# A change to a kernel

A Trainium2 kernel in raw Bass. Each change is traced through the code before it is run; then its result is given, and at the end why.

## The inputs

From the reference program:

~~~python
D_MODEL = 1024
BATCH = 1
SEQ = 512
DEPTH = 1
CHUNK = 64
MEM_LEN = 256
MIX_DIM = D_MODEL
GLA_HEADS = 4
GLA_DV = MIX_DIM // 2 // GLA_HEADS
GLA_DK = GLA_DV // 2
GLA_GATE_RANK = 16
GLA_TAU = 16.0
SB_HEADS = 8
SB_HD = MIX_DIM // 2 // SB_HEADS
SB_BLOCK = 128
MEM_HEADS = 4
MEM_HD = D_MODEL // MEM_HEADS
N_EXPERTS = 32
TOP_K = 4
D_EXPERT = D_MODEL
SWIGLU_LIMIT = 7.0
SWIGLU_ALPHA = 1.702
EXPERT_BLOCK = 128
EPS = 1e-5
Q_G = GLA_HEADS * GLA_DK
V_G = GLA_HEADS * GLA_DV
SB_W = SB_HEADS * SB_HD
IN_SPLITS = (Q_G, Q_G, V_G, GLA_GATE_RANK, V_G, SB_W, SB_W, SB_W)
IN_DIM = sum(IN_SPLITS)
IN_OFFSETS = tuple(int(v) for v in np.cumsum(IN_SPLITS)[:-1])
kernel_name = "hybrid_gla_stickbreak_moe_block"
_drawn_inputs = setup_inputs
def setup_inputs(seed: int = 0) -> dict:
    key = jax.random.key(seed)
    ks = jax.random.split(key, 24)
    def nrm(k, shape, scale):
        return jax.random.normal(k, shape, jnp.float32) * scale
    def gain(k, shape):
        return 1.0 + 0.05 * jax.random.normal(k, shape, jnp.float32)
    L = DEPTH
    return {
        'x': nrm(ks[0], (BATCH, SEQ, D_MODEL), 1.0),
        'mem': nrm(ks[1], (BATCH, MEM_LEN, D_MODEL), 1.0),
        'g_mix': gain(ks[2], (L, D_MODEL)),
        'w_in': nrm(ks[3], (L, D_MODEL, IN_DIM), D_MODEL ** -0.5),
        'w_gla_gate': nrm(ks[4], (L, GLA_GATE_RANK, Q_G), GLA_GATE_RANK ** -0.5),
        'b_gla_gate': nrm(ks[5], (L, Q_G), 0.5),
        'g_gla_head': gain(ks[6], (L, GLA_DV)),
        'w_out': nrm(ks[7], (L, MIX_DIM, D_MODEL), MIX_DIM ** -0.5),
        'g_mem_q': gain(ks[8], (L, D_MODEL)),
        'g_mem_kv': gain(ks[9], (L, D_MODEL)),
        'w_mq': nrm(ks[10], (L, D_MODEL, MEM_HEADS * MEM_HD), D_MODEL ** -0.5),
        'w_mk': nrm(ks[11], (L, D_MODEL, MEM_HEADS * MEM_HD), D_MODEL ** -0.5),
        'w_mv': nrm(ks[12], (L, D_MODEL, MEM_HEADS * MEM_HD), D_MODEL ** -0.5),
        'w_mo': nrm(ks[13], (L, MEM_HEADS * MEM_HD, D_MODEL), (MEM_HEADS * MEM_HD) ** -0.5),
        'g_ffn': gain(ks[14], (L, D_MODEL)),
        'w_router': nrm(ks[15], (L, D_MODEL, N_EXPERTS), D_MODEL ** -0.5),
        'b_router': nrm(ks[16], (L, N_EXPERTS), 0.01),
        'w_gu': nrm(ks[17], (L, N_EXPERTS, D_MODEL, 2 * D_EXPERT), D_MODEL ** -0.5),
        'b_gu': nrm(ks[18], (L, N_EXPERTS, 2 * D_EXPERT), 0.02),
        'w_down': nrm(ks[19], (L, N_EXPERTS, D_EXPERT, D_MODEL), D_EXPERT ** -0.5),
        'b_down': nrm(ks[20], (L, N_EXPERTS, D_MODEL), 0.02),
        'g_final': gain(ks[21], (D_MODEL,)),
    }
def setup_inputs(seed=0):
    import zlib
    import numpy as np
    out = dict(_drawn_inputs(seed))
    spreads = {}
    factors = {'b_gu': 5.846, 'b_down': 6.682}
    for name, (base, spread) in spreads.items():
        noise = np.random.default_rng([zlib.crc32(name.encode()), seed]).standard_normal(out[name].shape)
        drawn = base * np.exp(spread * noise) if base else spread * noise
        out[name] = __import__('jax').numpy.asarray(drawn.astype(out[name].dtype))
    for name, factor in factors.items():
        out[name] = (out[name] * factor).astype(out[name].dtype)
    return out
~~~

## The kernel

This version passes the check below. Parts that the changes do not touch are left out, as marked.

~~~python
from contextlib import ExitStack
import numpy as np
import concourse.bass as bass
from concourse import mybir
F32 = mybir.dt.float32
F32R = mybir.dt.float32r
I32 = mybir.dt.int32
U32 = mybir.dt.uint32
ALU = mybir.AluOpType
ACT = mybir.ActivationFunctionType
AX = mybir.AxisListType
P = 128
T = 512
TT = T // P
D = 1024
KT = D // P
M = 256
MT_ = M // P
# ... lines 19 to 23 left out
MEM_HEADS = 4
# ... lines 25 to 44 left out
        self.names, self.bank, self.taker, self.before = [], {}, {}, {}
        self.last, self.next = {}, 0
    def add(self, name, taker, pool=tuple(range(8))):
        b = pool[self.next % len(pool)]
        self.next += 1
        self.before[name] = self.last.get(b)
        self.last[b] = name
        self.names.append(name)
        self.bank[name], self.taker[name] = b, taker
# ... lines 54 to 74 left out
ATTEND = [("pT", 0), ("pT", 1), ("oc", 0), ("pT", 2), ("pT", 3), ("oc", 1), ("oc", 2), ("oc", 3)]
LAST_ORDER = [(0, 0), (1, 0), (0, 1), (1, 1), (2, 0), (2, 1), (3, 0), (3, 1)]
FINAL = [(0, 0, D), (1, 0, D), (2, 0, D), (3, 0, 512), (3, 512, D)]
def plan_banks():
    plan = Banks()
    for j in range(4):
        plan.add(("qs", j), "dve")
    for j in range(4):
        plan.add(("ks", j), "dve")
    for i in range(TT):
        plan.add(("vs", i), "act" if i % 2 else "dve", pool=(6, 7))
    for p in range(PAIRS):
        for part in (0, 1):
            for g in (BETWEEN if 2 * p + part == 5 else []) + FILL[2 * p + part]:
                plan.add(g, "act" if g in ACT_FILL else "dve", pool=(6, 7))
        plan.add(("av", p), "dve", pool=(6, 7))
    for f in range(4):
        plan.add(("gT", f), "dve", pool=(6, 7))
    for i in range(TT):
        plan.add(("y1", i, 0), "dve", pool=tuple(range(4)))
    for kk in range(4):
        plan.add(("mT", kk), "dve")
# ... lines 97 to 116 stand in the diff
            if part[0] == "h3":
                for u in range(2):
                    plan.add(("h3", part[1], u), "act" if u or part[1] == 3 else "dve", pool=most)
            elif part[0] != "tb":
                plan.add(part, "dve", pool=most)
    plan.add(("table",), "dve", pool=(7,))
    plan.add(("count",), "dve", pool=(1,))
    plan.add(("tgate",), "dve", pool=(6,))
    plan.add(("gatesT",), "dve", pool=(7,))
    return plan
SB_SEG = [(0, 0, 0), (1, 0, 512), (2, 0, 896), (2, 256, 1152)]
SB_COLS = 1280
def build(nc, x, mem, g_mix, w_in, w_gla_gate, b_gla_gate, g_gla_head, w_out, g_mem_q, g_mem_kv,
          w_mq, w_mk, w_mv, w_mo, g_ffn, w_router, b_router, w_gu, b_gu, w_down, b_down, g_final,
          x_t, w_q, gain_cols, b_gu_t, out):
    plan = plan_banks()
    rows_dram = nc.dram_tensor("rows_scratch", [T, D], F32).ap()
    acc_dram = nc.dram_tensor("acc_scratch", [T + PADS, D], F32).ap()
    with ExitStack() as ctx:
        def sb(name, shape, dt=F32):
            return ctx.enter_context(nc.sbuf_tensor(name, shape, dt))
        def sem(name):
            return ctx.enter_context(nc.semaphore(name))
        ring = sb("ring", [P, 6, 4096])
        scratch = ring[:, 4:6, :].rearrange("p a b -> p (a b)")
# ... lines 142 to 147 stand in the diff
        mix_at = nc.sbuf_base
        MIX = sb("MIX", [P, KT, T])
        v_at = nc.sbuf_base
        VSb = sb("VSb", [P, 2048])
        vg_at = nc.sbuf_base
        VGb = sb("VGb", [P, 2048])
        RGb = sb("RGb", [P, 2048])
        STb = sb("STb", [P, 2048])
        q_at = nc.sbuf_base
        QGb = sb("QGb", [P, 1024])
        KDb = sb("KDb", [P, 1024])
        tab_at = nc.sbuf_base
        w_glr_r = sb("w_glr_split", [P, KT, 32], F32R)
        ident = sb("ident", [P, P])
        tri_at = nc.sbuf_base
# ... lines 163 to 165 left out
        before = sb("before", [P, P])
# ... lines 167 to 176 left out
        xn = A[:, :].rearrange("p (i d) -> p i d", i=TT)
        xT = A[:, :].rearrange("p (k t) -> p k t", k=KT)
        rstd_row = STb[:, 0:T]
        w_glr = MIX[:, 5, 0:KT * 16].rearrange("p (k c) -> p k c", k=KT)
        qsT = A[:, 0:2048].rearrange("p (j t) -> p j t", j=4)
        ksT = A[:, 2048:4096].rearrange("p (j t) -> p j t", j=4)
        vs = VSb[:, :].rearrange("p (i c) -> p i c", i=TT)
        sb_w = [scratch[:, 2560 * b:2560 * b + SB_COLS] for b in range(2)]
        sb_sp = [scratch[:, 2560 * b + SB_COLS:2560 * b + 2 * SB_COLS] for b in range(2)]
        kg = scratch[:, 5120:5120 + 1024].rearrange("p (i c) -> p i c", i=TT)
        log_a = scratch[:, 6208:6208 + 1024].rearrange("p (i c) -> p i c", i=TT)
        silu_t = [scratch[:, a:a + 512] for a in (7232, 5120)]
        glrT = KDb[0:33, 0:512]
        kd = KDb[:, :].rearrange("p (i c) -> p i c", i=TT)
        vg = VGb[:, :].rearrange("p (i c) -> p i c", i=TT)
        og = VGb[:, :].rearrange("p (i h d) -> p i h d", i=TT, h=4)
        rg = RGb[:, :].rearrange("p (i c) -> p i c", i=TT)
        qg = QGb[:, :].rearrange("p (j t) -> p j t", j=2)
        state = STb[:, :].rearrange("p (c j d) -> p c j d", c=N_CHUNKS, j=2)
# ... lines 196 to 206 stand in the diff
        logits = QGb[:, 320:448].rearrange("p (i e) -> p i e", i=TT)
        top_v = QGb[:, 448:480].rearrange("p (i k) -> p i k", i=TT)
        top_i = QGb[:, 480:512].rearrange("p (i k) -> p i k", i=TT)
# ... lines 210 to 223 left out
        h3T = [RGb[:, 1024 * b:1024 * b + 1024].rearrange("p (k t) -> p k t", k=KT) for b in range(2)]
        pick_rhs = STb[:, 0:16 * 3 * E].rearrange("p (n c) -> p n c", n=16)
        onehot = pick_rhs[:, :, 0:E]
        in_slot = [a[:, 384 * b:384 * b + K * C].rearrange("p (n c) -> p n c", n=K)
                   for a in (VSb, RGb) for b in range(2)]
# ... lines 229 to 254 left out
        oh_over = RGb[:, 1536:2048].rearrange("p (n e) -> p n e", n=16)
        over_slot = RGb[:, 0:16 * C].rearrange("p (n c) -> p n c", n=16)
        acc_f = KDb[0:C, COLS:2 * COLS]
        extra_row = KDb[0:C - CS, 2 * COLS:3 * COLS].bitcast(I32)
        src_row = KDb[0:C, 3 * COLS:4 * COLS].bitcast(I32)
        item_expert = KDb[:, 320:320 + MAX_ITEMS].bitcast(I32)
        item_col = KDb[:, 384:384 + MAX_ITEMS].bitcast(I32)
        pairs_less_1_i = KDb[:, 448:449].bitcast(I32)
        gather_idx = KDb[0:C, 449:450].bitcast(I32)
        scatter_idx = KDb[0:C - CS, 450:451].bitcast(I32)
        col_row = [KDb[:, 600 + 4 * n:604 + 4 * n] for n in range(2)]
        gate_col, tok_col, extra_gate = [[a[:, n:n + 1] for a in col_row] for n in range(3)]
        bias_col = [KDb[:, 456 + 16 * n:472 + 16 * n] for n in range(2)]
        iota_c = KDb[:, 488:488 + C]
        bonus = KDb[:, 568:600]
# ... lines 270 to 274 left out
        over_rhs = fl[:, 2 * KT * CP:2 * KT * CP + 16 * 3 * MORE].rearrange("p (n c) -> p n c", n=16)
        gl_rows = [A[:, 0:1536], VGb[:, 0:1536]]
        gate_t = [A[:, 1536:2304], RGb[:, 0:768]]
# ... lines 278 to 284 stand in the diff
        ring_r = nc.alloc_sbuf_tensor_at("ring_split", [P, 6, 4096], F32R, offset=ring_at)
        scratch_r = ring_r[:, 4:6, :].rearrange("p a b -> p (a b)")
        sb_hi = [scratch_r[:, 2560 * b:2560 * b + SB_COLS] for b in range(2)]
        sb_lo = [scratch_r[:, 2560 * b + SB_COLS:2560 * b + 2 * SB_COLS] for b in range(2)]
        neg_tri_r = nc.alloc_sbuf_tensor_at("neg_tri_r", [P, P], F32R, offset=tri_at)
        neg_ones_r = nc.alloc_sbuf_tensor_at("neg_ones_r", [P, P], F32R, offset=tri_at + P * 4)
        H_hi = nc.alloc_sbuf_tensor_at("H_hi", [P, KT, T], F32R, offset=h_at)
        H_lo = nc.alloc_sbuf_tensor_at("H_lo", [P, KT, T], F32R, offset=x_at)
# ... lines 293 to 298 stand in the diff
                                for name, at in (("y_hi", v_at), ("y_lo", v_at + 4096),
                                                 ("slot_tok", mix_at + 4 * 1536))]
        psum = ctx.enter_context(nc.psum_tensor("psum", [P, 8, 512], F32))
        def bank(name):
            return psum[:, plan.bank[name], :]
# ... lines 304 to 328 left out
        s_full = sem("psum_bank_filled")
        s_act_took = sem("bank_emptied_by_act")
# ... lines 331 to 348 left out
        s_kd = sem("decayed_keys_ready")
        s_rgexp = sem("silu_exp_ready")
        s_rgd = sem("silu_gate_ready")
# ... lines 352 to 357 stand in the diff
        s_accinit = sem("extra_sums_zeroed")
        s_zero = sem("zero_rows_built")
        s_x2b = sem("residual_with_bias_ready")
# ... lines 361 to 413 left out
        def wait_filled(eng, name):
            eng.wait_ge(s_full, plan.filled(name))
        def wait_emptied(eng, name):
            eng.wait_ge(s_act_took if plan.taker[name] == "act" else s_dve_took, plan.emptied(name))
# ... lines 418 to 484 left out
        def _(sp):
            for part in range(4):
                ks = slice(2 * part, 2 * part + 2)
                sp.dma_start(xT[:, ks, :], x_t[:, ks, :]).then_inc(s_xT[part], 16)
                sp.dma_start(slot(0)[:, ks, :], w_q[:, ks, :]).then_inc(s_q[part] if part < 3 else s_w[0], 16)
            for n, (s, src, after) in enumerate(LOADS):
# ... lines 491 to 498 left out
                if n == 1:
                    for u in range(2):
                        ks = slice(4 * u, 4 * u + 4)
                        sp.dma_start(slot(s)[:, ks, :], src[:, ks, :]).then_inc(s_w[s] if u else s_khalf, 16)
# ... lines 503 to 518 left out
            for i in range(TT):
                sp.dma_start(acc_dram[i * P:(i + 1) * P, :], no_sums).then_inc(s_accinit, 16)
# ... lines 521 to 534 left out
            sp.dma_start(g_fin, g_final.rearrange("(a d) -> a d", a=1).broadcast_to([P, D])).then_inc(s_gfin, 16)
# ... lines 536 to 568 left out
        def _(pe):
            mm = nc.tensor.matmul
# ... lines 571 to 611 left out
            for part in range(4):
                ks = (2 * part, 2 * part + 1)
# ... lines 614 to 808 left out
            for kk in range(4):
                b = begin(("mT", kk))
                for u in range(2):
                    for mi in range(MT_):
# ... lines 813 to 821 left out
            for c in range(4):
                name = ("mk0", "mk1")[c // 2]
                wait_split(name)
                b = begin(("km", c))
# ... lines 826 to 831 left out
            for mi in range(MT_):
                for half in range(2):
                    name = ("mv0", "mv1")[half]
                    wait_split(name)
                    b = begin(("vm", mi, half))
# ... lines 837 to 839 left out
            for j in range(8):
                name = ("mq0", "mq1")[j // 4]
                wait_split(name)
                b = begin(("qm", j))
# ... lines 844 to 862 stand in the diff
                    for mt in range(MT_):
                        b = begin(("pT", h, mt))
                        for i in range(TT):
                            last = nc.tensor.transpose(b[:, i * P:(i + 1) * P],
# ... lines 867 to 880 stand in the diff
                    mm(psum[:, 2, 0:P], lhsT=ones[:, :], rhs=ident[:, :], start=True, stop=True)
            def route_transpose(i):
                pe.wait_ge(s_res, TT + i + 1)
# ... lines 884 to 889 left out
            def route_logits(i):
# ... lines 891 to 893 left out
                for u in range(2):
                    wait_emptied(pe, ("h3", i, u))
                    for k in range(4 * u, 4 * u + 4):
                        last = mm(b[:, 0:E], lhsT=h3T[i % 2][:, k, :], rhs=w_rt[:, k, :], start=k == 0,
                                  stop=k == KT - 1)
                done(last)
            def route_ranks(i):
                b = begin(("rk", i))
                if i > 0:
                    pe.wait_ge(s_upto, i)
                    mm(b[:, 0:E], lhsT=ones[:, :], rhs=picks_upto[:, i - 1, :], start=True, stop=False)
# ... lines 905 to 908 left out
                done(mm(b[:, 0:E], lhsT=before[:, :], rhs=picks[:, i, :], start=i == 0, stop=True))
            def route_table(i):
# ... lines 911 to 914 left out
                for k in range(K):
                    last = mm(b[0:C, 0:2 * E], lhsT=in_slot[i][:, k, :], rhs=pick_rhs[:, K * i + k, 0:2 * E],
# ... lines 917 to 919 left out
            def route_gates():
                b = begin(("tgate",))
                for i in range(TT):
# ... lines 923 to 925 left out
                    for k in range(K):
                        last = mm(b[0:C, 0:E], lhsT=in_slot[i][:, k, :], rhs=pick_rhs[:, K * i + k, 2 * E:3 * E],
# ... lines 928 to 1165 left out
        def _(act):
# ... lines 1167 to 1170 left out
            def took(name, ins):
                assert plan.taker[name] == "act"
                ch_took[0] += 1
                assert plan.emptied(name) == ch_took[0], name
                ins.then_inc(s_act_took, 1)
# ... lines 1176 to 1179 left out
            def norm_rows(base, col):
                for i in range(TT):
# ... lines 1182 to 1184 left out
                    go(xn[:, i, :], X[:, i, :], ACT.Copy,
                       scale=rstd[:, col + i:col + i + 1]).then_inc(s_xn, 1)
# ... lines 1187 to 1189 left out
            def split_hi(name, u):
# ... lines 1191 to 1194 left out
                go(chunk_part(name, 0)[:, 4 * u:4 * u + 4, :], slot(s)[:, 4 * u:4 * u + 4, :],
                   ACT.Copy).then_inc(s_chi, 1)
# ... lines 1197 to 1200 left out
            for part in range(4):
                act.wait_ge(s_xT[part], 16)
                for k in (2 * part, 2 * part + 1):
                    go(H_hi[:, k, :], xT[:, k, :], ACT.Copy, scale=gcols[:, k:k + 1]).then_inc(s_ahi, 1)
                wait_q(act, part)
                ks = slice(2 * part, 2 * part + 2)
# ... lines 1207 to 1214 left out
            power_half(rstd[:, 0:TT], ssq[:, 0:TT], D).then_inc(s_r0, 1)
            act.wait_ge(s_small, 64)
            go(w_glr_r[:, :, 0:16], w_glr[:, :, :], ACT.Copy).then_inc(s_ahi, 1)
# ... lines 1218 to 1224 left out
            def gate_log():
# ... lines 1226 to 1228 left out
                go(KDb[:, :], KDb[:, :], ACT.Ln, bias=one_col[:, :]).then_inc(s_gzln, 1)
# ... lines 1230 to 1239 left out
            def rg_sigmoid(i):
# ... lines 1241 to 1248 left out
                go(t, t, ACT.Exp, scale=-1.0).then_inc(s_rgexp, 1)
            def og_rstd(tp):
# ... lines 1251 to 1260 left out
                go(rstd[:, cs], rstd[:, cs], ACT.Exp, scale=-0.5).then_inc(s_ogr, 1)
            def gT_hi(f):
                wait_filled(act, ("gT", f))
                go(H_hi[:, f, :], bank(("gT", f)), ACT.Copy, scale=gcols[:, 4 * KT:4 * KT + 1]).then_inc(s_ahi, 1)
# ... lines 1265 to 1273 left out
            def sb_split_hi(h):
                act.wait_ge(s_sbspm, h + 1)
                go(sb_hi[h % 2], sb_sp[h % 2], ACT.Copy).then_inc(s_sbhi, 1)
# ... lines 1277 to 1283 left out
            def mix_hi(f):
                wait_filled(act, ("rg", 3))
                wait_emptied(act, ("av", f - 4))
                go(H_hi[:, f, :], MIX[:, f, :], ACT.Copy).then_inc(s_ahi, 1)
# ... lines 1288 to 1326 left out
            for mi in range(MT_):
                ch.link(go(mem_junk, mem_rows[:, mi, :], ACT.Square, accum_out=ssq[:, 12 + mi:13 + mi]))
            ch.link(power_half(rstd[:, 12:14], ssq[:, 12:14], D))
            for mi in range(MT_):
                ins = go(mem_rows[:, mi, :], mem_rows[:, mi, :], ACT.Copy, scale=rstd[:, 12 + mi:13 + mi])
                if mi == 0:
                    ch.inc(ins)
            ins.then_inc(s_memn, 1)
            def res1(i):
# ... lines 1336 to 1343 stand in the diff
            for k in range(KT):
                wait_filled(act, ("mT", k // 2))
                go(mT_hi[:, k, :], bank(("mT", k // 2))[:, (k % 2) * 256:(k % 2) * 256 + 256], ACT.Copy,
                   scale=gcols[:, 2 * KT + k:2 * KT + k + 1]).then_inc(s_ahi, 1)
# ... lines 1348 to 1355 stand in the diff
                wait_filled(act, ("vm", mi, 1))
                took(("vm", mi, 1), go(vm[:, mi, 512:1024], bank(("vm", mi, 1)), ACT.Copy))
            wait_filled(act, ("mT", 3))
            for k in range(KT):
                wait_filled(act, ("h2T", k))
                go(H_hi[:, k, :], bank(("h2T", k)), ACT.Copy, scale=gcols[:, KT + k:KT + k + 1])\
                    .then_inc(s_ahi, 1)
# ... lines 1363 to 1371 stand in the diff
                for i in range(TT):
                    act.wait_ge(s_smax, TT * hp + i + 1)
                    b = bank(("sc", i, hp))
                    for u in range(2):
                        h = 2 * hp + u
                        c = 4 * i + h
                        ins = go(probs[:, i, h, :], b[:, u * 256:(u + 1) * 256], ACT.Exp,
                                 bias=neg_max[:, c:c + 1], accum_out=row_sum[:, c:c + 1])
                        if u == 0:
                            ch.inc(ins)
# ... lines 1382 to 1389 stand in the diff
                for dt in range(2):
                    wait_filled(act, ("oc", h, dt))
                    go(H_hi[:, 2 * h + dt, :], bank(("oc", h, dt)), ACT.Copy).then_inc(s_ahi, 1)
            def rstd_3(i):
                act.wait_ge(s_res, TT + i + 1)
                ch.link(go(xn[:, i, :], X[:, i, :], ACT.Square, accum_out=ssq[:, 8 + i:9 + i]))
                power_half(rstd[:, 8 + i:9 + i], ssq[:, 8 + i:9 + i], D).then_inc(s_r3, 1)
            def rows_3(i):
                act.wait_ge(s_r3, i + 1)
                go(xn[:, i, :], X[:, i, :], ACT.Copy, scale=rstd[:, 8 + i:9 + i]).then_inc(s_xn, 1)
            def h3_out(i, u=1):
# ... lines 1401 to 1403 left out
                took(("h3", i, u), go(h3T[i % 2][:, 4 * u:4 * u + 4, :].rearrange("p k t -> p (k t)"),
                                      bank(("h3", i, u)), ACT.Copy))
# ... lines 1406 to 1428 left out
            def rows_copy(t, b, big):
                act.wait_ge(s_gused, 4 * t + 4)
                ins = go(gl_rows[b][:, 0:1024].rearrange("p (a b) -> p a b", a=2), psum[:, BANK[b]:BANK[b] + 2, :], ACT.Copy)
                if big:
                    ins = go(gl_rows[b][:, 1024:1536], psum[:, BANK[b] + 2, :], ACT.Copy)
                ins.then_inc(s_srow, 1)
            def sigmoid(t, b, big):
                act.wait_ge(s_sgmin, t + 1)
                n = KT * (CP if big else CS)
                go(sig_t[b][:, 0:n], gate_t[b][:, 0:n], ACT.Sigmoid, scale=ALPHA).then_inc(s_ssig, 1)
# ... lines 1439 to 1466 left out
            for half in range(2):
                at = slice((1 - half) * CS, (2 - half) * CS)
                go(y_hi[at, half, :], psum[at, 2, :], ACT.Copy, scale=gate_col[1][at, :]).then_inc(s_yhi, 1)
            nc.scalar.preload_act_table_set("natural_log_exp_and_others")
            for i in range(TT):
                act.wait_ge(s_xfin, (3, 4, 6, 8)[i])
                ch.link(go(xn[:, i, :], X[:, i, :], ACT.Square, accum_out=ssq[:, i:i + 1]))
                power_half(rstd[:, i:i + 1], ssq[:, i:i + 1], D).then_inc(s_fss, 1)
        @block.vector
        def _(dve):
# ... lines 1477 to 1479 left out
            def took(name, ins):
                assert plan.taker[name] == "dve"
                n_took[0] += 1
                assert plan.emptied(name) == n_took[0], name
                ins.then_inc(s_dve_took, 1)
            def copy_out(name, dst, scale=None):
                wait_filled(dve, name)
                if scale is None:
                    took(name, v.tensor_copy(dst, bank(name)))
                else:
                    took(name, v.tensor_scalar(dst, bank(name), scale, None, ALU.mult))
            def split_lo(name, u):
# ... lines 1492 to 1494 left out
                ks = slice(4 * u, 4 * u + 4)
# ... lines 1496 to 1498 left out
            def split_chunk_lo(name):
                split_lo(name, 0)
                split_lo(name, 1)
# ... lines 1502 to 1505 left out
            for part in range(4):
                ks = slice(2 * part, 2 * part + 2)
# ... lines 1508 to 1517 left out
            v.tensor_copy(rstd_row, bank(("ks", 3))).then_inc(s_rrow, 1)
# ... lines 1519 to 1526 left out
            v.tensor_tensor(w_glr_r[:, :, 16:32], w_glr[:, :, :], w_glr_r[:, :, 0:16].bitcast(F32),
                            ALU.subtract).then_inc(s_alo, 1)
# ... lines 1529 to 1545 left out
            def gla_gate(tp):
                dve.wait_ge(s_ogr, tp + 1)
                dve.wait_ge(s_rgd, 2 * tp + 2)
                for i in (2 * tp, 2 * tp + 1):
                    for h in range(4):
                        c = 16 + 4 * i + h
                        ins = v.scalar_tensor_tensor(og[:, i, h, :], og[:, i, h, :], rstd[:, c:c + 1],
# ... lines 1553 to 1556 left out
            def decay_keys():
                for j in range(2):
                    wait_emptied(dve, ("gs", j))
                for i in range(2):
                    ins = v.tensor_tensor(kd[:, 2 * i:2 * i + 2, :], kd[:, 2 * i:2 * i + 2, :],
# ... lines 1562 to 1565 left out
            def rg_gate(i):
                dve.wait_ge(s_rgexp, i + 1)
                v.tensor_tensor(rg[:, i, :], rg[:, i, :], silu_t[i % 2], ALU.mult).then_inc(s_rgd, 1)
            def fill(g):
# ... lines 1570 to 1595 left out
                elif kind == "U":
                    u = g[1]
                    prev = ("U", u - 1)
                    for step in range(4):
# ... lines 1600 to 1604 left out
                        else:
                            for j in range(2):
                                ins = v.scalar_tensor_tensor(
# ... lines 1608 to 1622 left out
            def log_decay():
                la = log_a.rearrange("p i c -> p (i c)")
                dve.wait_ge(s_gzln, 1)
                v.scalar_tensor_tensor(la, la, 0.0, KDb[:, :], ALU.min, ALU.subtract).then_inc(s_loga, 1)
            def mix_lo(f):
                dve.wait_ge(s_ahi, hi_count(("mix", f)))
                v.tensor_tensor(MIX_lo[:, f, :], MIX[:, f, :], H_hi[:, f, :].bitcast(F32),
                                ALU.subtract).then_inc(s_alo, 1)
# ... lines 1631 to 1661 left out
            split_chunk_lo("rg")
# ... lines 1663 to 1698 left out
            split_chunk_lo("out1")
            def add_residual(stage, i, half):
# ... lines 1701 to 1703 left out
                took((stage, i, half), v.tensor_tensor(X[:, i, o:o + 512], X[:, i, o:o + 512],
                                                       bank((stage, i, half)), ALU.add))
                if half == 1:
# ... lines 1707 to 1713 stand in the diff
            for kk in range(4):
                wait_filled(dve, ("mT", kk))
                dve.wait_ge(s_ahi, hi_count(("mT", 2 * kk + 1)))
# ... lines 1717 to 1721 left out
                        ch.inc(ins)
                took(("mT", kk), ins)
            for i in range(TT):
# ... lines 1725 to 1732 stand in the diff
            copy_out(("vm", 1, 0), vm[:, 1, 0:512])
            for k in range(KT):
                wait_filled(dve, ("h2T", k))
# ... lines 1736 to 1744 stand in the diff
                ch.link(v.reciprocal(row_sum[:, c:c + 2], row_sum[:, c:c + 2]))
                v.tensor_tensor(probs[:, i, 2 * hp:2 * hp + 2, :], probs[:, i, 2 * hp:2 * hp + 2, :],
                                row_sum[:, c:c + 2].unsqueeze(2).broadcast_to([P, 2, M]),
                                ALU.mult).then_inc(s_prob, 1)
            def score_max(i, hp):
                wait_filled(dve, ("sc", i, hp))
                c = 4 * i + 2 * hp
                v.reduce_max(neg_max[:, c:c + 2], bank(("sc", i, hp)).rearrange("p (a b) -> p a b", a=2), AX.X,
                             negate=True).then_inc(s_smax, 1)
            groups = [(i, hp) for hp in range(2) for i in range(TT)]
            for n in range(2 * TT):
                score_max(*groups[n])
                if n > 0:
                    normalize(*groups[n - 1])
# ... lines 1759 to 1765 stand in the diff
                for dt in range(2):
                    wait_filled(dve, ("oc", h, dt))
                    took(("oc", h, dt), rest(MIX_lo[:, 2 * h + dt, :], bank(("oc", h, dt)), 1.0,
                                             H_hi[:, 2 * h + dt, :], ("oc", h, dt)))
            dve.wait_ge(s_route_w, 32)
            v.tensor_tensor(w_rt, w_rt, gcols[:, 3 * KT:4 * KT].unsqueeze(2).broadcast_to([P, KT, E]), ALU.mult)\
                .then_inc(s_wrt, 1)
            def h3_out(i):
# ... lines 1774 to 1776 left out
                took(("h3", i, 0), v.tensor_copy(h3T[i % 2][:, 0:4, :].rearrange("p k t -> p (k t)"),
# ... lines 1778 to 1780 left out
            def choose(i):
                tile = slice(K * i, K * i + K)
                wait_filled(dve, ("lg", i))
                dve.wait_ge(s_r3, i + 1)
                took(("lg", i), v.scalar_tensor_tensor(logits[:, i, :], bank(("lg", i))[:, 0:E],
                                                       rstd[:, 8 + i:9 + i], b_rt, ALU.mult, ALU.add))
# ... lines 1787 to 1789 left out
                v.tensor_single_scalar(neg_v0[:, i:i + 1], top_v[:, i, 0:1], -1.0, ALU.mult).then_inc(s_negv, 1)
# ... lines 1791 to 1804 left out
                ch.inc(v.tensor_scalar(pick_rhs[:, tile, E:2 * E], onehot[:, tile, :], tok_less[:, i:i + 1], None,
                                       ALU.mult))
            def weigh(i):
                tile = slice(K * i, K * i + K)
                dve.wait_ge(s_gexp, i + 1)
                ch.link(v.reciprocal(gsum[:, i:i + 1], gsum[:, i:i + 1]))
                ch.link(v.tensor_scalar(gate4[:, i, :], gate4[:, i, :], gsum[:, i:i + 1], None, ALU.mult))
                ch.inc(v.tensor_tensor(pick_rhs[:, tile, 2 * E:3 * E], onehot[:, tile, :],
                                       over_picks(gate4[:, i, :], E), ALU.mult))
# ... lines 1814 to 1973 left out
            def xT_out(t, b, big):
# ... lines 1975 to 1978 left out
                if big:
                    for u in range(2):
                        ins = v.tensor_tensor(xs[b][:, 4 * u:4 * u + 4, 0:C],
                                              psum[:, BANK[b] + u, 0:4 * C].rearrange("p (k c) -> p k c", k=4),
                                              gains[:, 4 * u:4 * u + 4, :].broadcast_to([P, 4, C]), ALU.mult)
                else:
                    ins = v.tensor_tensor(xs[b][:, :, 0:CS], psum[:, BANK[b], :].rearrange("p (k c) -> p k c", k=KT),
# ... lines 1986 to 1994 left out
            def add_bias(b, u, to, big):
                bias = bias_col[b][:, 8 * u:8 * u + 8].rearrange("p (h b) -> p b h", h=2).unsqueeze(3)
                ins = v.tensor_tensor(to[:, 0:512].rearrange("p (b h c) -> p b h c", b=4, h=2),
                                      psum[:, BANK[b] + u, :].rearrange("p (b h c) -> p b h c", b=4, h=2),
                                      bias.broadcast_to([P, 4, 2, CS]), ALU.add)
                if big:
                    turned = psum[:, BANK[b] + 2, :].rearrange("p (b u h c) -> p u b h c", b=4, u=2, h=2)
                    for half in range(2):
                        ins = v.tensor_tensor(to[:, 512:768].rearrange("p (b h c) -> p h b c", b=4, h=2)[:, half, :, :],
# ... lines 2004 to 2006 left out
            def activate(st, t, b, big):
# ... lines 2008 to 2020 left out
                v.scalar_tensor_tensor(gate, lin, 1.0, gate, ALU.add, ALU.mult).then_inc(s_sact, 1)
# ... lines 2022 to 2027 left out
            def y_out(t, b, big, bank=5, extra=2):
# ... lines 2029 to 2039 left out
                for h in range(2):
                    at = slice(h * CS, h * CS + CS)
                    half = h if b == 0 else 1 - h
                    ins = v.scalar_tensor_tensor(y_lo[at, half, :], psum[at, bank, :], gate_col[b][at, :],
# ... lines 2044 to 2117 left out
            for half in range(2):
                dve.wait_ge(s_yhi, t + 2 + half)
                at = slice((1 - half) * CS, (2 - half) * CS)
                v.scalar_tensor_tensor(y_lo[at, half, :], psum[at, 2, :], gate_col[1][at, :],
                                       y_hi[at, half, :].bitcast(F32), ALU.mult, ALU.subtract).then_inc(s_ylo, 1)
# ... lines 2123 to 2129 left out
            def final_rows(n):
                i, a, b = FINAL[n]
                dve.wait_ge(s_fss, i + 1)
                v.scalar_tensor_tensor(xn[:, i, a:b], X[:, i, a:b], rstd[:, i:i + 1], g_fin[:, a:b], ALU.mult,
                                       ALU.mult).then_inc(s_fout, 1)
# ... lines 2135 to 2143 left out
        def _(pool):
# ... lines 2145 to 2156 left out
            def keep(tile, cmp, cm, step, base=0):
                ch.inc(g.affine_select(out=tile, in_=tile, compare_op=cmp, fill=0.0, base=base,
                                       pattern=[[step, P]], channel_multiplier=cm))
# ... lines 2160 to 2185 left out
                for h in (2 * p + 2, 2 * p + 3):
                    if h < SB_HEADS:
                        mask_softplus(h)
# ... lines 2189 to 2194 stand in the diff
            ch.inc(g.iota(iota_o, pattern=[[1, 32]], base=0, channel_multiplier=0, **imp))
            ch.inc(g.iota(iota_c, pattern=[[1, C]], base=0, channel_multiplier=0, **imp))
            ch.inc(g.iota(tok_less, pattern=[[P, TT]], base=-T, channel_multiplier=1, **imp))
            ch.inc(g.iota(pad_row, pattern=[[0, 1]], base=T, channel_multiplier=1, **imp))
# ... lines 2199 to 2205 left out
            def first_gather(t):
                if t > 0:
                    pool.wait_ge(s_xt, t)
                g.indirect_dma_start(out=x_rows, out_offset=None, in_=rows_dram[:, :],
                                     in_offset=bass.IndirectOffsetOnAxis(src_row[:, t:t + 1], 0),
                                     bounds_check=T - 1, oob_is_err=False)\
                    .then_inc(s_xrow, 16)
            def rows_in(t, col, slots):
# ... lines 2214 to 2217 left out
                g.indirect_dma_start(out=x_rows[0:slots, :], out_offset=None, in_=rows_dram[:, :],
                                     in_offset=bass.IndirectOffsetOnAxis(gather_idx[0:slots, :], 0),
                                     bounds_check=T - 1, oob_is_err=False)\
                    .then_inc(s_xrow, 16)
            def rows_add(n, col):
                pool.wait_ge(s_yrow, n + 1)
                g.tensor_copy(scatter_idx, extra_row[:, bass.ds(col, 1)]).then_inc(s_sidx, 1)
                pool.wait_ge(s_accinit, 16 * TT)
# ... lines 2226 to 2239 left out
            g.iota(iota_tok, pattern=[[1, T]], base=0, channel_multiplier=0, **imp).then_inc(s_toki, 1)
# ... lines 2241 to 2280 left out
~~~

## The check

Each version is built for the chip and then run in the instruction-level simulator with its race detector on. The run must end, and the outputs must be finite and agree with the reference within bounds. A version can fail by a data race, a semaphore race, a deadlock, NaN or inf, wrong values, a read of memory that it has not written, or a refusal by the build. The simulator fills memory that was never written with NaN and refuses most reads of bytes that still belong to an earlier tile.

## Change 1, to the kernel above

~~~diff
--- before.py
+++ after.py
@@ -97,20 +97,20 @@
     for i in range(TT):
         plan.add(("y1", i, 1), "dve")
     for c in range(4):
-        plan.add(("km", c), "act" if c % 2 else "dve")
+        plan.add(("km", c), "dve")
     for mi in range(MT_):
         for half in range(2):
             plan.add(("vm", mi, half), "act" if half else "dve")
     for k in range(KT):
         plan.add(("h2T", k), "dve")
     for j in range(8):
-        plan.add(("qm", j), "act" if j % 2 else "dve")
+        plan.add(("qm", j), "dve")
     for hp in range(2):
         for i in range(TT):
             plan.add(("sc", i, hp), "act")
     for step in ATTEND:
         for part in range(2):
-            plan.add(step + (part,), "act" if step[0] == "pT" and part else "dve")
+            plan.add(step + (part,), "dve")
     most = tuple(range(7))
     for step in ROUTE:
         for part in step[3:] + (step[:3],):
@@ -142,6 +142,7 @@
         x_at = nc.sbuf_base
         ring_at = x_at - 4 * 6 * 4096
         X = sb("X", [P, TT, D])
+        a_at = nc.sbuf_base
         A = sb("A", [P, 4096])
         h_at = nc.sbuf_base
         H = sb("H", [P, KT, T])
@@ -196,11 +197,8 @@
         gla_junk = MIX[:, 0, 0:P]
         mem_rows = VSb[:, :].rearrange("p (i d) -> p i d", i=MT_)
         mem_junk = STb[:, 0:D]
-        kmT = RGb[:, :].rearrange("p (k m) -> p k m", k=KT)
         vm = STb[:, :].rearrange("p (i d) -> p i d", i=MT_)
-        qmT = A[:, :].rearrange("p (j t) -> p j t", j=8)
         probs = scratch[:, 0:4096].rearrange("p (i h m) -> p i h m", i=TT, h=MEM_HEADS)
-        probsT = scratch[:, 4096:8192].rearrange("p (h m t) -> p h m t", h=MEM_HEADS, m=MT_)
         neg_max = QGb[:, 0:16]
         row_sum = QGb[:, 16:32]
         w_rt = QGb[:, 32:32 + KT * E].rearrange("p (k e) -> p k e", k=KT)
@@ -278,7 +276,7 @@
         lin_t = [A[:, 2304:3072], RGb[:, 768:1536]]
         sig_t = [A[:, 3072:3840], STb[:, 0:768]]
         iota_tok = VGb[:, 1536:2048]
-        no_sums = VGb[:, 0:D]
+        no_sums = KDb[:, 0:D]
         sums_at_end = [gu_half for s in (4, 5) for gu_half in (ring[:, s, 0:D], ring[:, s, 2 * D:3 * D])]
         bias_gates = STb[:, 1536:2048]
         bias_rhs = H[:, 6:8, :].rearrange("p a b -> p (a b)")
@@ -293,6 +291,14 @@
         MIX_lo = nc.alloc_sbuf_tensor_at("MIX_lo", [P, KT, T], F32R, offset=mix_at)
         x_first = nc.alloc_sbuf_tensor_at("x_first", [P, TT, D], F32, offset=vg_at)
         mT_hi = nc.alloc_sbuf_tensor_at("mT_hi", [P, KT, M], F32R, offset=vg_at)
+        qm_hi = nc.alloc_sbuf_tensor_at("qm_hi", [P, KT, T], F32R, offset=a_at)
+        qm_lo = scratch_r[:, 4096:8192].rearrange("p (j t) -> p j t", j=KT)
+        km_hi = nc.alloc_sbuf_tensor_at("km_hi", [P, KT, M], F32R, offset=vg_at + 8192)
+        km_lo = nc.alloc_sbuf_tensor_at("km_lo", [P, KT, M], F32R, offset=v_at)
+        vm_hi = nc.alloc_sbuf_tensor_at("vm_hi", [P, MT_, D], F32R, offset=vg_at)
+        vm_lo = nc.alloc_sbuf_tensor_at("vm_lo", [P, MT_, D], F32R, offset=vg_at + 16384)
+        pT_hi = scratch_r[:, 4096:8192].rearrange("p (h m t) -> p h m t", h=MEM_HEADS, m=MT_)
+        pT_lo = nc.alloc_sbuf_tensor_at("pT_lo", [P, MEM_HEADS, MT_, T], F32R, offset=a_at)
         mT_lo = nc.alloc_sbuf_tensor_at("mT_lo", [P, KT, M], F32R, offset=q_at)
         tab = nc.alloc_sbuf_tensor_at("slot_table", [P, COLS, 4], F32, offset=tab_at)
         y_hi, y_lo, slot_tok = [nc.alloc_sbuf_tensor_at(name, [P, 2, 512], F32R, offset=at)
@@ -352,6 +358,11 @@
         s_ogr = sem("gla_rstd_ready")
         s_og = sem("gla_rows_ready")
         s_memn = sem("mem_rows_normed")
+        s_kmhi = sem("mem_keys_hi_ready")
+        s_vmhi = sem("mem_values_hi_ready")
+        s_vmlo = sem("mem_values_lo_ready")
+        s_qmhi = sem("mem_queries_hi_ready")
+        s_pthi = sem("turned_probs_hi_ready")
         s_smax = sem("score_max_ready")
         s_prob = sem("probs_normalized")
         s_rowsout = sem("rows_stored")
@@ -844,19 +855,21 @@
                 done(contract_split(b, lambda lo, k: chunk_part(name, lo)[:, k, (j % 4) * P:(j % 4 + 1) * P],
                                     lambda lo, k: (MIX_lo if lo else H_hi)[:, k, :],
                                     before_k=lambda n, k: wait_emptied(pe, ("h2T", k))))
-            for name in (("qm", 6), ("qm", 7), ("km", 2), ("km", 3)):
-                wait_emptied(pe, name)
+            wait_emptied(pe, ("km", 3))
             for hp in range(2):
+                wait_emptied(pe, ("qm", 4 * hp + 3))
                 for i in range(TT):
                     b = begin(("sc", i, hp))
                     for u in range(2):
-                        h = 2 * hp + u
                         for dt in range(2):
-                            last = mm(b[:, u * 256:(u + 1) * 256], lhsT=qmT[:, 2 * h + dt, i * P:(i + 1) * P],
-                                      rhs=kmT[:, 2 * h + dt, :], start=dt == 0, stop=dt == 1)
+                            j = 4 * hp + 2 * u + dt
+                            for n, (lo_q, lo_k) in enumerate(((0, 0), (0, 1), (1, 0))):
+                                last = mm(b[:, u * 256:(u + 1) * 256],
+                                          lhsT=(qm_lo if lo_q else qm_hi)[:, j, i * P:(i + 1) * P],
+                                          rhs=(km_lo if lo_k else km_hi)[:, j, :],
+                                          start=dt == 0 and n == 0, stop=dt == 1 and n == 2)
                     done(last)
-            for name in (("vm", 1, 0), ("vm", 1, 1)):
-                wait_emptied(pe, name)
+            pe.wait_ge(s_vmlo, 1)
             for stage, h in ATTEND:
                 if stage == "pT":
                     pe.wait_ge(s_prob, TT * (h // 2 + 1))
@@ -867,14 +880,17 @@
                                                        probs[:, i, h, mt * P:(mt + 1) * P], ident[:, :])
                         done(last)
                 else:
-                    for mt in range(MT_):
-                        wait_emptied(pe, ("pT", h, mt))
+                    pe.wait_ge(s_pthi, 2 * h + 2)
                     for dt in range(2):
                         b = begin(("oc", h, dt))
-                        for mt in range(MT_):
-                            o = h * 256 + dt * P
-                            last = mm(b, lhsT=vm[:, mt, o:o + P], rhs=probsT[:, h, mt, :],
-                                      start=mt == 0, stop=mt == 1)
+                        o = h * 256 + dt * P
+                        for n, (lo_v, lo_p) in enumerate(((0, 0), (1, 0), (0, 1))):
+                            if lo_p:
+                                wait_emptied(pe, ("pT", h, 1))
+                            for mt in range(MT_):
+                                last = mm(b, lhsT=(vm_lo if lo_v else vm_hi)[:, mt, o:o + P],
+                                          rhs=(pT_lo if lo_p else pT_hi)[:, h, mt, :],
+                                          start=n == 0 and mt == 0, stop=n == 2 and mt == 1)
                         done(last)
             def keep_clock(n):
                 for _ in range(n):
@@ -1336,8 +1352,8 @@
                 act.wait_ge(s_res, i + 1)
             def km_out(c):
                 wait_filled(act, ("km", c))
-                took(("km", c), go(kmT[:, 2 * c:2 * c + 2, :].rearrange("p a b -> p (a b)"),
-                                   bank(("km", c)), ACT.Copy))
+                go(km_hi[:, 2 * c:2 * c + 2, :].rearrange("p a b -> p (a b)"), bank(("km", c)), ACT.Copy)\
+                    .then_inc(s_kmhi, 1)
             act.wait_ge(s_rgd, TT)
             split_chunk_hi("mk0")
             wait_filled(act, ("mT", 0))
@@ -1348,8 +1364,10 @@
             split_chunk_hi("mk1")
             norm_rows(res1, 4)
             split_chunk_hi("mv0")
+            km_out(0)
             km_out(1)
             split_chunk_hi("mv1")
+            km_out(2)
             km_out(3)
             split_chunk_hi("mq0")
             for mi in range(MT_):
@@ -1363,9 +1381,12 @@
             act.dma_start(w_rt, w_router[0].rearrange("(k p) e -> p k e", p=P)).then_inc(s_route_w, 16)
             act.dma_start(b_rt, b_router[0:1, :].broadcast_to([P, E])).then_inc(s_route_w, 16)
             split_chunk_hi("mq1")
-            for j in (1, 3, 5, 7):
+            for name in (("vm", 1, 0), ("vm", 1, 1)):
+                wait_emptied(act, name)
+            go(vm_hi[:, :, :], vm, ACT.Copy).then_inc(s_vmhi, 1)
+            for j in range(8):
                 wait_filled(act, ("qm", j))
-                took(("qm", j), go(qmT[:, j, :], bank(("qm", j)), ACT.Copy, scale=1.0 / 16.0))
+                go(qm_hi[:, j, :], bank(("qm", j)), ACT.Copy, scale=1.0 / 16.0).then_inc(s_qmhi, 1)
                 if j == 5:
                     split_chunk_hi("mo0")
             for hp in range(2):
@@ -1382,8 +1403,9 @@
                     took(("sc", i, hp), ins)
             for stage, h in ATTEND:
                 if stage == "pT":
-                    wait_filled(act, ("pT", h, 1))
-                    took(("pT", h, 1), go(probsT[:, h, 1, :], bank(("pT", h, 1)), ACT.Copy))
+                    for mt in range(MT_):
+                        wait_filled(act, ("pT", h, mt))
+                        go(pT_hi[:, h, mt, :], bank(("pT", h, mt)), ACT.Copy).then_inc(s_pthi, 1)
                     if h == 3:
                         split_chunk_hi("mo1")
                     continue
@@ -1707,7 +1729,12 @@
                     dve.wait_ge(s_dve_took, n_took[0])
                     dve.sem_inc(s_res, 1)
             def km_out(c):
-                copy_out(("km", c), kmT[:, 2 * c:2 * c + 2, :].rearrange("p a b -> p (a b)"))
+                wait_filled(dve, ("km", c))
+                dve.wait_ge(s_kmhi, c + 1)
+                ks = slice(2 * c, 2 * c + 2)
+                took(("km", c), v.tensor_tensor(km_lo[:, ks, :].rearrange("p a b -> p (a b)"), bank(("km", c)),
+                                                km_hi[:, ks, :].rearrange("p a b -> p (a b)").bitcast(F32),
+                                                ALU.subtract))
             for i in range(TT):
                 add_residual("y1", i, 0)
             split_chunk_lo("mk0")
@@ -1725,8 +1752,10 @@
                 add_residual("y1", i, 1)
             split_chunk_lo("mk1")
             km_out(0)
+            km_out(1)
             split_chunk_lo("mv0")
             km_out(2)
+            km_out(3)
             split_chunk_lo("mv1")
             copy_out(("vm", 0, 0), vm[:, 0, 0:512])
             split_chunk_lo("mq0")
@@ -1736,9 +1765,15 @@
                 took(("h2T", k), rest(MIX_lo[:, k, :], bank(("h2T", k)), gcols[:, KT + k:KT + k + 1],
                                       H_hi[:, k, :], ("h2T", k)))
             split_chunk_lo("mq1")
-            for j in (0, 2, 4, 6):
-                copy_out(("qm", j), qmT[:, j, :], 1.0 / 16.0)
-            split_chunk_lo("mo0")
+            dve.wait_ge(s_vmhi, 1)
+            v.tensor_tensor(vm_lo[:, :, :], vm, vm_hi[:, :, :].bitcast(F32), ALU.subtract).then_inc(s_vmlo, 1)
+            for j in range(8):
+                wait_filled(dve, ("qm", j))
+                dve.wait_ge(s_qmhi, j + 1)
+                took(("qm", j), v.scalar_tensor_tensor(qm_lo[:, j, :], bank(("qm", j)), 1.0 / 16.0,
+                                                       qm_hi[:, j, :].bitcast(F32), ALU.mult, ALU.subtract))
+                if j == 5:
+                    split_chunk_lo("mo0")
             def normalize(i, hp):
                 wait_emptied(dve, ("sc", i, hp))
                 c = 4 * i + 2 * hp
@@ -1759,7 +1794,11 @@
             normalize(TT - 1, 1)
             for stage, h in ATTEND:
                 if stage == "pT":
-                    copy_out(("pT", h, 0), probsT[:, h, 0, :])
+                    for mt in range(MT_):
+                        wait_filled(dve, ("pT", h, mt))
+                        dve.wait_ge(s_pthi, 2 * h + mt + 1)
+                        took(("pT", h, mt), v.tensor_tensor(pT_lo[:, h, mt, :], bank(("pT", h, mt)),
+                                                            pT_hi[:, h, mt, :].bitcast(F32), ALU.subtract))
                     if h == 3:
                         split_chunk_lo("mo1")
                     continue
@@ -2189,6 +2228,7 @@
             wait_filled(pool, ("vm", 1, 1))
             g.memset(no_sums, 0.0).then_inc(s_zero, 1)
             wait_filled(pool, ("y2", 0, 0))
+            pool.wait_ge(s_accinit, 16 * TT)
             ch.inc(g.memset(tab[:, :, :], 0.0))
             imp = dict(allow_small_or_imprecise_dtypes=True)
             ch.inc(g.iota(iota_e, pattern=[[1, E]], base=0, channel_multiplier=0, **imp))
~~~

### Trace

1. Hunks in order.
- `plan_banks`: odd `km`, odd `qm` and odd `pT` banks change taker from "act" to "dve"; pools unchanged.
- `a_at` is recorded before `A`.
- `kmT`, `qmT`, `probsT` go.
- `no_sums` moves from `VGb[:, 0:D]` to `KDb[:, 0:D]`.
- New F32R names: `qm_hi` (A), `qm_lo` (scratch 4096:8192), `km_hi` (RGb), `km_lo` (VSb), `vm_hi` (VGb), `vm_lo` (STb), `pT_hi` (scratch 4096:8192), `pT_lo` (A).
- Five new semaphores.
- PE: scores and `oc` become three-product sums, with new waits.
- ACT: hi copies for km, vm, qm, pT.
- DVE: lo subtractions for the same; `mo0` lo split moves to j == 5.
- Pool: waits `s_accinit` before the table memset.

2. Sizes. `qm_hi` is 8·512·4 = 16384 bytes and A is 4096·4 = 16384. `km_hi`, `km_lo`, `vm_hi`, `vm_lo` are each 8192, the size of RGb, VSb, VGb, STb, whose starts are `vg_at + 8192`, `v_at`, `vg_at`, `vg_at + 16384`. `pT_lo` is 4·2·512·4 = 16384, all of A. The scratch half is 4096 floats, enough for 8·512 and for 4·2·512. Everything overlays existing space and fits exactly.

3. Do the bank counts still match? DVE's `took` asserts plan order. Plan: `mT` 0–3, `y1(i,1)`, `km` 0–3, `vm(0,0)`, `vm(1,0)`, `h2T` 0–7, `qm` 0–7, then each ATTEND step with parts 0, 1. The DVE code: `mT`, the y1 second halves, `km_out(0..3)`, the vm copies, `h2T`, `qm` 0–7, then pT 0,0; 0,1; 1,0; 1,1; oc 0,0 and so on. ACT keeps `vm(0,1)`, `vm(1,1)` and the eight `sc`. No assertion trips.

4. km. ACT writes `km_hi` after `wait_filled(act, ("km", c))` and raises `s_kmhi`; c = 0 gives 1, c = 3 gives 4. DVE waits `c + 1`, so the two engines never read one bank together. VSb held `mem_rows`, but the PE transposes reading it precede the km matmuls, and matmuls finish in program order. PE's `wait_emptied(pe, ("km", 3))` covers all four, as DVE is FIFO and each lo waited for its hi. Can the new DVE wait jam the chunk splits? DVE reaches `km_out(0)` after lo mk1; ACT reaches it after hi mk1, `norm_rows` and hi mv0. Hi mv0 comes before DVE's lo mv0 as before, and the km matmuls need only mk0 and mk1. Likewise `km_out(2)` on ACT comes after hi mv1, while DVE needs hi mv0 and `s_kmhi` 3 and 4 before lo mv1. PE does not need an emptied km bank to produce another km: eight banks rotate. No cycle in the printed lines.

5. vm. ACT waits for `vm(1,0)` and `vm(1,1)` to be emptied, so all four quarters of `vm` stand in STb. `vm_hi` overwrites VGb, where `mT_hi` lived; its last PE readers are the vm matmuls, already finished. DVE waits `s_vmhi` 1, then subtracts with `vm_lo` lying exactly on `vm`. Does in-place work? Each element is read and written at one address, and a `tensor_tensor` has no two-port mode per the Trainium skill's VectorE page, so no half runs ahead. Both inputs start at partition 0. DVE's own earlier copies are ordered through ACT's wait on `s_dve_took`. PE's `s_vmlo` wait implies `vm_hi` too.

6. qm. `qm_hi[j]` goes into A, where `xn` stood; its PE readers, the `h2T` transposes, finish before any qm is filled. `s_qmhi` runs 1 to 8 and DVE waits `j + 1`. With scale 1/16 applied in both, lo is `bank/16 - hi`: consistent. At j == 5 both engines split mo0, ACT first; DVE's lo needs ACT's hi, which follows ACT's j = 5 copy. ACT then goes to 6 and 7 without needing DVE. No circular wait.

7. `qm_lo` sits in the second scratch slot, used from the qm phase onward, earlier than `probsT` was. Could a weight chunk still be there? The chunk-to-slot map is left out. What prints is that the stick-breaking phase holds slots 4 and 5 as scratch while weights stream through others, and that `probs` fills slot 4 while mo1 is split. This points to weights staying in slots 0–3 in the qm phase, but it is not closed by a printed line. Earlier scratch contents (`sb_sp`, `log_a`, `silu_t`) were consumed before the mixing output that PE needed for y1.

8. Scores. For hp = 0 PE waits for `qm` 3 emptied and uses j = 0..3; for hp = 1 `qm` 7 and j = 4..7, so j = 4·hp + 2u + dt matches the old 2h + dt. `start` is set once and `stop` once per u. The second u's `start` clears written-bits for the bank, but the first u's sum is complete and its data stay, as the Trainium skill's PSUM page says. Six matmuls per half: hi·hi, hi·lo, lo·hi, all F32R on both sides.

9. pT. `pT_hi` overwrites `qm_lo` and `pT_lo` overwrites `qm_hi`. A filled pT transpose lies after all score matmuls on PE, so neither is still read. `s_pthi` follows ATTEND: h0 gives 1, 2; h3 gives 7, 8; DVE waits 2h + mt + 1. PE waits 2h + 2 for hi, then `("pT", h, 1)` emptied for lo, which covers mt = 0. `oc` starts at n = 0, mt = 0 and stops at n = 2, mt = 1. ACT and DVE both do pT 0, pT 1, then oc 0, as PE does. Later, `xn` rows are rewritten only after `s_res >= TT + i + 1`, hence after y2 and all oc.

10. `no_sums` in KDb. `mT_lo` starts at `q_at` and spans 8192 bytes, QGb plus KDb. Is the memset too early? It follows `wait_filled(pool, ("vm", 1, 1))`, the last matmul that reads `mT_lo`. The old place would have been overwritten by `vm_hi`, so the move, or an order between the two, is needed. KDb is next written by the `iota_c` iota, columns 488 on, while SP's DMAs may still read zeros; the added `pool.wait_ge(s_accinit, 16 * TT)` is the full 64 of four DMAs. Could that wait hang? SP's accinit DMAs need `s_zero`, raised earlier in Pool's queue, and stand behind loads; lines 503 to 518 are left out, but y2, already awaited by Pool, needs the mo loads itself. Other writers of KDb in this window may stand in left-out lines; `b_rt` is not shown. `iota_tok` writes VGb after y2, when `vm_hi` is dead.

11. Legality: ACT and DVE read PSUM with one PSUM operand each; all writes to F32R views go to SBUF; Pool touches no PSUM. Splitting only adds precision.

12. Weighing: every printed hazard closes. The riskiest new access is `qm_lo` in scratch slot 5, supported by slot 4's parallel use and not by a printed map; next is the KDb zero row, closed by the `s_accinit` wait. The forecast is that the version passes, the residue being the unseen slot map and KDb users.

Verdict before the run: it passes the check (chance of passing: 81 in 100).

### Result

The version passed the check. It also gave the right result on a Trainium2 chip.

## Why change 1 passed

A near version failed with a data race:

~~~text
RaceCondition: Single-core race (core 0)
WRITE(vm_hi_60) without proper synchronization with prior op WRITE(VGb) which is Pool instruction #87, but this WRITE is only synchronized with Pool instructions through #86.
Prior Instruction I-6236 :  PL Memset wait:S[psum_bank_filled]>=68 out=[dt.float32@VGb_set:[[2048, 128], [1, 1024]]] mode=Const constant=0  update:S[zero_rows_built]++1
Current Instruction I-4424 : ACT Activation wait:S[bank_emptied_by_act]>=9 out=[dt.float32r@vm_hi_60_set:[[2048, 128], [1, 2048]]] in=[dt.float32@STb_set:[[2048, 128], [1, 2048]], 0, 1, 0] func=ActivationFunctionType.Copy  update:S[mem_values_hi_ready]++1
~~~

From that version to this one:

~~~diff
--- before.py
+++ after.py
@@ -277,5 +277,5 @@
         sig_t = [A[:, 3072:3840], STb[:, 0:768]]
         iota_tok = VGb[:, 1536:2048]
-        no_sums = VGb[:, 0:D]
+        no_sums = KDb[:, 0:D]
         sums_at_end = [gu_half for s in (4, 5) for gu_half in (ring[:, s, 0:D], ring[:, s, 2 * D:3 * D])]
         bias_gates = STb[:, 1536:2048]
@@ -2229,4 +2229,5 @@
             g.memset(no_sums, 0.0).then_inc(s_zero, 1)
             wait_filled(pool, ("y2", 0, 0))
+            pool.wait_ge(s_accinit, 16 * TT)
             ch.inc(g.memset(tab[:, :, :], 0.0))
             imp = dict(allow_small_or_imprecise_dtypes=True)
~~~

The break that the near version shows is the zero row. This change puts `vm_hi` on VGb (`offset=vg_at`), where `no_sums` used to stand. In the near version the Pool memset I-6236, `S[psum_bank_filled]>=68`, and the ACT copy I-4424, `S[bank_emptied_by_act]>=9`, are both released by progress on the `vm` banks. Neither waits for the other: the message says ACT is synchronized only through Pool #86, and the memset is #87. The detector's rule, from the message, is that two writes to the same bytes need an ordering.

`no_sums = KDb[:, 0:D]` removes the shared bytes. KDb holds the upper half of `mT_lo` (8192 bytes from `q_at`, over QGb and KDb). Its last readers are the `vm` matmuls, so `wait_filled(pool, ("vm", 1, 1))` orders the new memset after them; the Trainium skill states that matmuls complete in program order.

The new place has a later writer on Pool: `iota_c` at `KDb[:, 488:488 + C]`. SP's four DMAs `sp.dma_start(acc_dram[...], no_sums)` may still be reading then. `pool.wait_ge(s_accinit, 16 * TT)`, 64 in all, holds that iota until they have landed. A version with the move but without this wait was not run.

The trace in hindsight. Step 10 decided it: it found that `vm_hi` takes the old place, that the `vm(1,1)` fill covers `mT_lo`, and that the full 64 on `s_accinit` guards KDb. The near run's message confirms the first point; the added wait's own need has no run.

One sentence is false: step 11's "Splitting only adds precision". The old matmuls took plain F32 operands (`qmT`, `kmT`, `vm`, `probsT`), while the new sums put three F32R products in their place and leave out lo·lo. The pass shows only that the result stays within the bounds. The closing ranking put `qm_lo` first and the zero row second, while the near version broke at the zero row.

Step 7 rested on an unprinted chunk-to-slot map. Step 10 guessed at left-out SP lines and called `iota_c` the next KDb writer though the places of `iota_e`, `iota_o` and others are not printed. The pass settles, for this program in the simulator, that neither doubt gave a race or hang; the chip run gave the right result.

To carry over. When a change lays a new buffer over old bytes, list every writer and every reader of those bytes, on the same engine too, including a memset of a constant row, and look for an ordering between each of them and the new write; if that row moves, check its last DMA reader against the next writer at the new place.
